# A change to a kernel

A Trainium2 kernel in raw Bass. Each change is traced through the code before it is run; then its result is given, and at the end why.

## The inputs

From the reference program:

~~~python
D_MODEL = 1024
BATCH = 1
SEQ = 512
DEPTH = 2
MEM_LEN = 256
EPS = 1e-6
ROPE_THETA = 500000.0
Q_BLOCK = 128
DIFF_HEADS = 8
DIFF_HEAD_DIM = 64
DIFF_V_DIM = 2 * DIFF_HEAD_DIM
DIFF_ROT_DIM = DIFF_HEAD_DIM // 4
DIFF_QK_WIDTH = DIFF_HEADS * 2 * DIFF_HEAD_DIM
DIFF_V_WIDTH = DIFF_HEADS * DIFF_V_DIM
DIFF_LAMBDA_STD = 0.1
MLA_HEADS = 8
MLA_Q_LORA = 512
MLA_KV_LORA = 256
MLA_NOPE_DIM = 64
MLA_ROPE_DIM = 32
MLA_V_DIM = 64
MLA_QK_DIM = MLA_NOPE_DIM + MLA_ROPE_DIM
MLA_V_WIDTH = MLA_HEADS * MLA_V_DIM
CROSS_HEADS = 4
CROSS_HEAD_DIM = 128
CROSS_WIDTH = CROSS_HEADS * CROSS_HEAD_DIM
N_BRANCHES = 3
FFN_HIDDEN = -(-8 * D_MODEL // (3 * 256)) * 256
IN_SIZES = (DIFF_QK_WIDTH, DIFF_QK_WIDTH, DIFF_V_WIDTH, MLA_Q_LORA, MLA_KV_LORA, MLA_ROPE_DIM, CROSS_WIDTH, N_BRANCHES * D_MODEL)
IN_COLS = sum(IN_SIZES)
IN_SPLIT_POINTS = tuple(sum(IN_SIZES[:j + 1]) for j in range(len(IN_SIZES) - 1))
kernel_name = "hybrid_diffattn_mla_memxattn_gated_trunk"
def setup_inputs(seed: int = 0) -> dict:
    key = jax.random.key(seed)
    ks = iter(jax.random.split(key, 32))
    def w(shape):
        return jax.random.normal(next(ks), shape, jnp.float32) * (shape[-2] ** -0.5)
    def gain(shape):
        return 1.0 + 0.02 * jax.random.normal(next(ks), shape, jnp.float32)
    x = jax.random.normal(next(ks), (BATCH, SEQ, D_MODEL), jnp.float32)
    mem = jax.random.normal(next(ks), (BATCH, MEM_LEN, D_MODEL), jnp.float32)
    offsets = jax.random.randint(next(ks), (BATCH, 1), 0, 1024, dtype=jnp.int32)
    positions = offsets + jnp.arange(SEQ, dtype=jnp.int32)[None, :]
    return {
        "x": x,
        "mem": mem,
        "positions": positions,
        "attn_norm_w": gain((DEPTH, D_MODEL)),
        "w_in": w((DEPTH, D_MODEL, IN_COLS)),
        "diff_lambda": DIFF_LAMBDA_STD * jax.random.normal(next(ks), (DEPTH, 4, DIFF_HEAD_DIM), jnp.float32),
        "diff_subln_w": gain((DEPTH, DIFF_V_DIM)),
        "w_o_diff": w((DEPTH, DIFF_V_WIDTH, D_MODEL)),
        "mla_q_norm_w": gain((DEPTH, MLA_Q_LORA)),
        "mla_w_uq": w((DEPTH, MLA_Q_LORA, MLA_HEADS * MLA_QK_DIM)),
        "mla_kv_norm_w": gain((DEPTH, MLA_KV_LORA)),
        "mla_w_ukv": w((DEPTH, MLA_KV_LORA, MLA_HEADS * (MLA_NOPE_DIM + MLA_V_DIM))),
        "w_o_mla": w((DEPTH, MLA_V_WIDTH, D_MODEL)),
        "mem_norm_w": gain((DEPTH, D_MODEL)),
        "w_mem_kv": w((DEPTH, D_MODEL, 2 * CROSS_WIDTH)),
        "w_o_cross": w((DEPTH, CROSS_WIDTH, D_MODEL)),
        "w_out": w((DEPTH, D_MODEL, D_MODEL)),
        "ffn_norm_w": gain((DEPTH, D_MODEL)),
        "w_gate_up": w((DEPTH, D_MODEL, 2 * FFN_HIDDEN)),
        "w_down": w((DEPTH, FFN_HIDDEN, D_MODEL)),
        "final_norm_w": gain((D_MODEL,)),
    }
def setup_inputs(seed=0):
    import zlib
    import numpy as np
    out = dict(_drawn_inputs(seed))
    spreads = {}
    factors = {'attn_norm_w': 2.793,
     'diff_subln_w': 4.478,
     'mla_q_norm_w': 8.0,
     'mla_kv_norm_w': 8.0,
     'mem_norm_w': 8.0,
     'ffn_norm_w': 2.901,
     'final_norm_w': 2.949}
    for name, (base, spread) in spreads.items():
        noise = np.random.default_rng([zlib.crc32(name.encode()), seed]).standard_normal(out[name].shape)
        drawn = base * np.exp(spread * noise) if base else spread * noise
        out[name] = __import__('jax').numpy.asarray(drawn.astype(out[name].dtype))
    for name, factor in factors.items():
        out[name] = (out[name] * factor).astype(out[name].dtype)
    return out
~~~

## The kernel

This version passes the check below. Parts that the changes do not touch are left out, as marked.

~~~python
import math
from contextlib import ExitStack
import numpy as np
import concourse.bass as bass
from concourse import mybir
F32 = mybir.dt.float32
F32R = mybir.dt.float32r
BF16 = mybir.dt.bfloat16
I32 = mybir.dt.int32
ACT = mybir.ActivationFunctionType
ALU = mybir.AluOpType
AX = mybir.AxisListType
P = 128
D = 1024
SEQ = 512
MEM = 256
DEPTH = 2
EPS = 1e-6
THETA = 500000.0
KD = D // P
NT = SEQ // P
NM = MEM // P
HEADS = 8
CROSS = 4
ROT_D, ROT_M = 16, 32
Q_LORA, KV_LORA = 512, 256
QT, KVT = Q_LORA // P, KV_LORA // P
FFN = 2816
FT = FFN // P
# ... lines 30 to 35 left out
LN_EXP = "natural_log_exp_and_others"
AHEAD = 3
CAUSAL = NT * (NT + 1) // 2 * P
G_ATTN, G_FFN, G_MEM, G_Q, G_KV, G_SUB, G_LAM, G_N = 0, 8, 16, 24, 28, 30, 31, 32
# ... lines 40 to 43 left out
class Tally:
    def __init__(self, sem, by, before=1, **stages):
        self.sem, self.by, self.start, total = sem, by, {}, 0
        for name, (per, steps) in stages.items():
            self.start[name] = (total, per)
            total += per * steps
        self.total, self.before = total, before
    def at(self, layer, stage, step=0, k=0):
        base, per = self.start[stage]
        return layer * self.total + step * per + (self.before + base + k)
    def index(self, layer, stage, step=0, k=0):
        base, per = self.start[stage]
        return layer * self.total + step * per + (base + k)
    def end(self, layers):
        return self.before + layers * self.total
def build_trunk(nc, x, mem, positions, attn_norm_w, w_in, diff_lambda, diff_subln_w, w_o_diff,
# ... lines 60 to 62 left out
    with ctx:
        def sem(name):
            return ctx.enter_context(nc.semaphore(name))
# ... lines 66 to 73 left out
        xT = here("xT", [P, KD, SEQ])
        h_hi = here("h_hi", [P, KD, SEQ], F32R)
        h_lo = here("h_lo", [P, KD, SEQ], F32R)
        raw = [here(f"raw{s}", [P, KD * P]) for s in range(2)]
        w_hi = [here(f"w_hi{s}", [P, KD * P], F32R) for s in range(4)]
        w_lo = [here(f"w_lo{s}", [P, KD * P], F32R) for s in range(4)]
        tables_d = here("tables_d", [P, 2, SEQ])
# ... lines 81 to 95 left out
        x_sum = here("x_sum", [P, SEQ])
        rstd_x = nc.alloc_sbuf_tensor_at("rstd_x", [P, SEQ], F32, offset=x_sum_at)
        square = here("square", [P, SEQ])
# ... lines 99 to 101 left out
        def at(name, offset, shape, dt=F32):
            return nc.alloc_sbuf_tensor_at(name, shape, dt, offset=base + offset)
        KB = 1024
        outs = at("outs", 0, [P, 16, SEQ])
        outs_lo = at("outs_lo", 0, [P, 16, SEQ], F32R)
        mem_hi = at("mem_hi", 0, [P, KD, MEM], F32R)
        mem_lo = at("mem_lo", 8 * KB, [P, KD, MEM], F32R)
        ckv_raw = at("ckv_raw", 0, [P, KVT, SEQ])
# ... lines 110 to 116 stand in the diff
        ckv_lo = at("ckv_lo", 52 * KB, [P, KVT, SEQ], F32R)
        T = 56 * KB
        p_a = at("p_a", T, [P, CAUSAL])
        p_b = at("p_b", T + 5 * KB, [P, CAUSAL])
        pt_hi = at("pt_hi", T + 10 * KB, [P, CAUSAL], F32R)
        pt_lo = at("pt_lo", T + 15 * KB, [P, CAUSAL], F32R)
        v_hi = at("v_hi", T + 20 * KB, [P, NT, P], F32R)
        v_lo = at("v_lo", T + 22 * KB, [P, NT, P], F32R)
        mv_hi = at("mv_hi", T + 24 * KB, [P, NT, P], F32R)
# ... lines 126 to 135 left out
        pair = at("pair", T + 42 * KB, [P, 2, SEQ])
# ... lines 137 to 141 left out
        hid_hi = at("hid_hi", 0, [P, FT, SEQ], F32R)
        hid_lo = at("hid_lo", 44 * KB, [P, FT, SEQ], F32R)
        sig_f = at("sig_f", 88 * KB, [P, 2, SEQ])
        gated = at("gated", 92 * KB, [P, SEQ])
        hid = at("hid", 94 * KB, [P, 2, SEQ])
# ... lines 147 to 153 stand in the diff
        lam_sum = at("lam_sum", 36 * KB, [P, DEPTH * 2])
        lam_exp = at("lam_exp", 36 * KB + 64, [P, DEPTH * 2])
        mem_ss = at("mem_ss", 36 * KB + 128, [P, NM])
        mem_rstd = at("mem_rstd", 36 * KB + 192, [P, NM])
        pos_i = at("pos_i", 36 * KB + 256, [P, NT], I32)
        pos_f = at("pos_f", 36 * KB + 320, [P, NT])
        freq = at("freq", 36 * KB + 384, [P, 24])
        ang = at("ang", 37 * KB, [P, NT, 24])
        turns = at("turns", 38 * KB, [P, NT, 24])
# ... lines 163 to 166 left out
        rope_t = at("rope_t", 44 * KB, [P, 4, NT, P])
        mem_sq = at("mem_sq", 52 * KB, [P, D])
# ... lines 169 to 173 left out
        flip = [bank("flip0"), bank("flip1")]
        att = bank("att")
        ssq = score[2]
        raw_full = [sem("raw_full0"), sem("raw_full1")]
        SLOTS = dict(C=(4, CROSS), A=(4, 1), B=(4, HEADS), E=(20, 2), F=(4, 2), G=(4, FT // 2), H=(8, 4))
        slot_hi = Tally(sem("slot_hi"), "act", **SLOTS)
# ... lines 180 to 196 left out
        xq_copied = Tally(sem("xq_copied"), "ve", C=(1, CROSS))
        v_copied = Tally(sem("v_copied"), "ve", B=(1, HEADS))
        gate_out = Tally(sem("gate_out"), "ve", E=(12, 2))
        mla_ready = Tally(sem("mla_ready"), "ve", A=(1, 1), B=(2, HEADS))
        diff_ready = Tally(sem("diff_ready"), "ve", B=(2, HEADS))
        SSQ = dict(N1=(1, 1), A=(2, 1), B=(1, HEADS), N2=(1, 1))
        ssq_full = Tally(sem("ssq_full"), "pe", **SSQ)
        ssq_read = Tally(sem("ssq_read"), "act", **SSQ)
        rms_ready = Tally(sem("rms_ready"), "act", **SSQ)
        SQ = dict(C=(1, CROSS), F=(4, 2), H=(2, 4))
        tile_ready = Tally(sem("tile_ready"), "ve", **SQ)
        sq_done = Tally(sem("sq_done"), "act", KD + 1, **SQ)
        sq_added = Tally(sem("sq_added"), "ve", KD + 1, **SQ)
        ckv_copied = Tally(sem("ckv_copied"), "ve", A=(2, 1))
        ckv_squared = Tally(sem("ckv_squared"), "act", A=(2, 1))
        a_squared = Tally(sem("a_squared"), "act", B=(1, HEADS))
        NORM = dict(A=(QT + KVT, 1), F=(4, 2), H=(2, 4))
        pair_ready = Tally(sem("pair_ready"), "ve", KD + 1, **NORM)
# ... lines 215 to 221 stand in the diff
        outs_split = Tally(sem("outs_split"), "ve", E=(16, 1))
        sig_ready = Tally(sem("sig_ready"), "act", E=(12, 2))
        od_used = Tally(sem("od_used"), "ve", E=(4, 2))
        om_used = Tally(sem("om_used"), "ve", E=(4, 2))
# ... lines 226 to 229 left out
        HID = dict(G=(2, FT // 2))
        gate_read = Tally(sem("gate_read"), "ve", **HID)
        silu_sig = Tally(sem("silu_sig"), "act", **HID)
        gate_used = Tally(sem("gate_used"), "ve", **HID)
        hid_ready = Tally(sem("hid_ready"), "ve", **HID)
# ... lines 235 to 251 stand in the diff
            vec_step,
        ]
        def start_counts(engine, by):
            for t in tallies:
                if t.by == by:
                    engine.sem_inc(t.sem, 1)
# ... lines 258 to 279 stand in the diff
                for col, src in parts:
                    n, width = src.shape[1], src.shape[2]
                    sp.dma_start(raw[s % 2][:, col:col + n * width].rearrange("p (k n) -> p k n", k=n),
                                 src).then_inc(raw_full[s % 2], 16)
# ... lines 284 to 328 left out
                            slot(l, "H", jj, 4 * e + c, (0, tiles(w_down, l, k, k + 3, jj * (2 * P) + e * P)),
                                 (3 * P, tiles(w_down, l, k + 3, k + n, jj * (2 * P) + e * P)))
                            k += n
            for s in range(AHEAD + 1):
                sp.wait_ge(slot_lo.sem, slot_lo.end(DEPTH) + s - 1)
# ... lines 334 to 341 left out
        def _(pool):
# ... lines 343 to 382 left out
        def _(pe):
# ... lines 384 to 425 left out
            def causal_flip(l, h, n, part):
# ... lines 427 to 429 left out
                fills = ((0,), (1,)) if part == 0 else ((2, 3),)
# ... lines 431 to 464 left out
            def head(l, h, n):
                if n is not None:
                    project_v(l, n)
                pe.wait_ge(diff_ready.sem, diff_ready.at(l, "B", h, 2))
                causal_scores(l, h, 1, qT, kT, slice(0, 64))
                causal_flip(l, h, 0, 0)
                if n is not None:
                    pe.wait_ge(ssq_read.sem, ssq_read.at(l, "B", h))
# ... lines 473 to 488 left out
                pe.wait_ge(diff_ready.sem, diff_ready.at(l, "B", h + 1 if n is None else n, 0 if n is None else 1))
                mm(proj[1][:, :], ones[:, :], a_sq[:, :], start=True, stop=True).then_inc(ssq_full.sem, 1)
            def cross_scores(l, i):
                pe.wait_ge(kv_copied.sem, kv_copied.at(l, "C", i, 2))
                pe.wait_ge(xq_copied.sem, xq_copied.at(l, "C", i, 1))
# ... lines 494 to 505 left out
            def cross_attend(l, i):
                pe.wait_ge(flip_read.sem, flip_read.at(l, "C", i, 4))
                pe.wait_ge(att_read.sem, att_read.at(l, "C", i))
                product([(att[:, :], v_hi[:, j, :], v_lo[:, j, :], pt_hi[:, j * SEQ:(j + 1) * SEQ], pt_lo[:, j * SEQ:(j + 1) * SEQ])
                         for j in range(NM)]).then_inc(att_full.sem, 1)
            def flip_memory(l, i):
                pe.wait_ge(kv_copied.sem, kv_copied.at(l, "C", i, 2))
                for j in range(NM):
                    b = flip_bank(l, "C", i, j)
                    nc.tensor.transpose(b[:, 0:P], vT[:, j * P:(j + 1) * P], ident[:, :]).then_inc(flip_full.sem, 1)
            def project_xq(l, i, before=None):
                unit(l, "C", i, 0, 0, (kv_copied, kv_copied.at(l, "C", i)), KD, h_rhs, before=before).then_inc(slot_done.sem, 1)
            def project_mem(l, i, s, b, free):
                unit(l, "C", i, s, b, free, KD, lambda k: (mem_hi[:, k, :], mem_lo[:, k, :]), cols=MEM).then_inc(slot_done.sem, 1)
# ... lines 520 to 542 stand in the diff
                sum_squares(l, "N1", 0, x_sum[:, :])
                pe.wait_ge(memh_lo.sem, memh_lo.at(l, "N1", 0, KD))
                project_mem(l, 0, 1, 1, (tile_ready, tile_ready.at(l, "C")))
                project_mem(l, 0, 2, 0, (xq_copied, xq_copied.at(l, "C", 0, 1)))
# ... lines 547 to 560 left out
                pe.wait_ge(sq_added.sem, sq_added.at(l, "F"))
                sum_squares(l, "A", 0, q_sum[:, :])
                cross_flip(l, i)
                unit(l, "A", 0, 1, 1, (tile_ready, tile_ready.at(l, "C", CROSS)), KD, h_rhs).then_inc(slot_done.sem, 1)
                cross_attend(l, i)
                unit(l, "A", 0, 2, 0, (ckv_copied, ckv_copied.at(l, "A", 0, 1)), 4, h_rhs, width=96, stop=False).then_inc(slot_done.sem, 1)
# ... lines 567 to 569 left out
                pe.wait_ge(mla_ready.sem, mla_ready.at(l, "B", 0))
# ... lines 571 to 574 left out
                pe.wait_ge(ssq_read.sem, ssq_read.at(l, "B", 0))
# ... lines 576 to 582 left out
                with pe.Fori(0, 2) as jj:
                    for e in range(4):
                        s = 5 * e
                        unit(l, "E", jj, s, 0, (om_used, om_used.at(l, "E", jj, e)), KD, h_rhs).then_inc(slot_done.sem, 1)
                        if e == 0:
                            pe.wait_ge(ssq_read.sem, ssq_read.at(l, "B", HEADS))
                        unit(l, "E", jj, s + 1, 1, (oc_used, oc_used.at(l, "E", jj, e)), KD, h_rhs).then_inc(slot_done.sem, 1)
                        unit(l, "E", jj, s + 2, 0, (gate_out, gate_out.at(l, "E", jj, 3 * e + 1)), KD, h_rhs).then_inc(slot_done.sem, 1)
# ... lines 591 to 609 left out
                unit(l, "G", 0, 0, 0, (tile_ready, tile_ready.at(l, "F", 1, 3)), KD, h_rhs,
                     before=lambda k: pe.wait_ge(pair_lo.sem, pair_lo.at(l, "F", 0, k + 1))).then_inc(slot_done.sem, 1)
                pe.wait_ge(sq_added.sem, sq_added.at(l, "H"))
                sum_squares(l, "N2", 0, x_sum[:, :])
                unit(l, "G", 0, 1, 1, (tile_ready, tile_ready.at(l, "H")), KD, h_rhs).then_inc(slot_done.sem, 1)
                def gate_up(t, e):
                    unit(l, "G", t, 2 * e, 0, (gate_read, gate_read.at(l, "G", t, e)), KD, h_rhs).then_inc(slot_done.sem, 1)
                    unit(l, "G", t, 2 * e + 1, 1, (hid_ready, hid_ready.at(l, "G", t, e)), KD, h_rhs).then_inc(slot_done.sem, 1)
# ... lines 618 to 626 left out
                                pe.wait_ge(gate_read.sem, gate_read.at(l, "G", FT // 2))
                            if e == 0:
                                pe.wait_ge(hid_split.sem, hid_split.at(l, "G", 0, k + n))
                            unit(l, "H", jj, 4 * e + c, e, (tile_ready, tile_ready.at(l, "H", jj, e - 1)) if c == 0 else None, n, lambda q, k=k: (hid_hi[:, k + q, :], hid_lo[:, k + q, :]),
                                 start=c == 0, stop=c == 3).then_inc(slot_done.sem, 1)
# ... lines 632 to 645 left out
        def _(act):
            sc = nc.scalar
            start_counts(act, "act")
            def copy(out, in_):
                return sc.activation(out, in_, ACT.Copy)
# ... lines 651 to 656 left out
            def exps(l, stage, step, n, k, p, scale):
                _, bias, total, _ = stat[k]
                act.wait_ge(bias_ready.sem, bias_ready.at(l, stage, step, n + 1))
                for t in range(NT):
# ... lines 661 to 665 left out
                    sc.activation(dst, src, ACT.Exp, bias=bias[:, t:t + 1], scale=scale,
                                  accum_out=total[:, t:t + 1]).then_inc(exp_done.sem, 1)
# ... lines 668 to 684 left out
            def squares(l, stage, step, k, src):
                act.wait_ge(tile_ready.sem, tile_ready.at(l, stage, step, k + 1))
                act.wait_ge(sq_added.sem, sq_added.at(l, stage, step, k))
                scale = (Q_LORA if stage == "C" else D) ** -0.5
                sc.activation(square[:, :], src, ACT.Square, scale=scale).then_inc(sq_done.sem, 1)
            def rms(l, stage, step, k, sums=ssq, r=rstd):
                act.wait_ge(ssq_full.sem, ssq_full.at(l, stage, step, k + 1))
                sc.activation(r[:, :], sums[:, :], ACT.Ln, bias=eps[:, 0:1]).then_inc(ssq_read.sem, 1)
                act.wait_ge(ssq_read.sem, ssq_read.at(l, stage, step, k + 1))
                sc.activation(r[:, :], r[:, :], ACT.Exp, scale=-0.5).then_inc(rms_ready.sem, 1)
            def pair_high(l, stage, k, dst, step=0):
                act.wait_ge(pair_ready.sem, pair_ready.at(l, stage, step, k + 1))
                copy(dst, pair[:, k % 2, :]).then_inc(pair_hi.sem, 1)
            def head(l, h, n, e):
# ... lines 699 to 716 left out
                copy(o, att[64:128, :]).then_inc(att_read.sem, 1)
# ... lines 718 to 722 left out
                act.wait_ge(ssq_full.sem, ssq_full.at(l, "B", h))
                sc.activation(a_sq[:, :], att[:, :], ACT.Square, scale=float(P) ** -0.5).then_inc(a_squared.sem, 1)
# ... lines 725 to 733 left out
            def cross_high(l, i):
                act.wait_ge(att_full.sem, att_full.at(l, "C", i))
                for j in range(NM):
                    flip_high(l, "C", i, 2 + j, pt_hi[:, j * SEQ:(j + 1) * SEQ], flip[j][:, :])
            def memory_high(l, i):
                act.wait_ge(att_full.sem, att_full.at(l, "C", i))
                for j in range(NM):
                    flip_high(l, "C", i, j, v_hi[:, j, :], flip[j][:, 0:P])
# ... lines 742 to 791 stand in the diff
                memory_high(l, 0)
                with act.Fori(0, CROSS - 1) as i:
                    cross_step(l, i)
# ... lines 795 to 797 left out
                    out_cross(l, i + 1, 1, 1, kT[:, 0:MEM], MEM)
                    split_ahead(l, "C", i + 1, 2)
                    out_cross(l, i + 1, 2, 0, vT[:, 0:MEM], MEM)
# ... lines 801 to 806 left out
                for j in range(KVT):
                    act.wait_ge(ckv_copied.sem, ckv_copied.at(l, "A", 0, j + 1))
                    sc.activation(ckv_sq[:, j, :], ckv_raw[:, j, :], ACT.Square, scale=float(KV_LORA) ** -0.5).then_inc(ckv_squared.sem, 1)
# ... lines 810 to 835 left out
                for k in range(16):
                    copy(outs_hi[:, k, :], outs[:, k, :]).then_inc(outs_split_hi.sem, 1)
                with act.Fori(0, 2) as jj:
                    for e in range(4):
                        for g in range(3):
# ... lines 841 to 843 left out
                            act.wait_ge(gate_out.sem, gate_out.at(l, "E", jj, 3 * e + g + 1))
                            sc.activation(sig[:, g, :], sig[:, g, :], ACT.Sigmoid).then_inc(sig_ready.sem, 1)
# ... lines 846 to 850 left out
                        copy(mix_hi[:, bass.ds(jj * 4 + e, 1), :].rearrange("p a n -> p (a n)"), mix[:, :]).then_inc(mix_split_hi.sem, 1)
# ... lines 852 to 862 left out
                def gate_up(t):
                    for e in range(2):
                        if e:
                            split_ahead(l, "G", t, 2)
                        act.wait_ge(gate_read.sem, gate_read.at(l, "G", t, e + 1))
                        act.wait_ge(gate_used.sem, gate_used.at(l, "G", t))
                        sc.activation(sig_f[:, e, :], gate_n[:, :], ACT.Sigmoid).then_inc(silu_sig.sem, 1)
                        split_ahead(l, "G", t, 2 * e + 1)
                        act.wait_ge(hid_ready.sem, hid_ready.at(l, "G", t, e + 1))
                        copy(hid_hi[:, bass.ds(t * 2 + e, 1), :].rearrange("p a n -> p (a n)"), hid[:, e, :]).then_inc(hid_split_hi.sem, 1)
                    split_ahead(l, "G", t, 4)
                gate_up(0)
# ... lines 875 to 880 stand in the diff
                            if e or c:
                                split_ahead(l, "H", jj, 4 * e + c)
                        if e:
                            split_ahead(l, "H", jj, 8)
                        squares(l, "H", jj, e, xT[:, bass.ds(jj * 2 + e, 1), :].rearrange("p a n -> p (a n)"))
                        pair_high(l, "H", e, h_hi[:, bass.ds(jj * 2 + e, 1), :].rearrange("p a n -> p (a n)"), jj)
            act.wait_ge(ssq_full.sem, ssq_full.end(DEPTH) + 1)
            sc.activation(rstd[:, :], ssq[:, :], ACT.Ln, bias=eps[:, 0:1]).then_inc(ssq_read.sem, 1)
            act.wait_ge(ssq_read.sem, ssq_read.end(DEPTH) + 1)
            sc.activation(rstd[:, :], rstd[:, :], ACT.Exp, scale=-0.5).then_inc(rms_ready.sem, 1)
            for n in range(1, 2 * NT, 2):
                act.wait_ge(y_flipped, n + 1)
                act.wait_ge(y_copied, n)
                copy(y_out[:, n // 2, 512:1024], flip[1][:, :]).then_inc(y_copied, 1)
        @block.vector
        def _(ve):
# ... lines 897 to 901 left out
            def end(stage):
                assert state["n"] == vec_step.start[stage][1], (stage, state["n"])
# ... lines 904 to 917 left out
            def maxima(l, stage, step, n, k, scale):
                top, bias, _, _ = stat[k]
# ... lines 920 to 929 left out
                v.tensor_scalar(bias[:, :], top[:, :], -scale, None, ALU.mult).then_inc(bias_ready.sem, 1)
            def invert(l, stage, step, n, k):
                _, _, total, inv = stat[k]
# ... lines 933 to 939 left out
            def flip_low(l, stage, step, k, dst, src, hi):
                ve.wait_ge(flip_hi.sem, flip_hi.at(l, stage, step, k + 1))
                v.tensor_tensor(dst, src, hi.bitcast(F32), ALU.subtract).then_inc(flip_read.sem, 1)
# ... lines 943 to 985 left out
            def head(l, h, n):
# ... lines 987 to 1013 left out
                ve.wait_ge(rms_ready.sem, rms_ready.at(l, "B", h, 1))
                v.scalar_tensor_tensor(one(outs, h), att[:, :], gl[:, G_SUB:G_SUB + 1], rstd[:, :], ALU.mult, ALU.mult).then_inc(att_read.sem, 1)
                end("B" if n is not None else "L")
            def cross_prob(l, i):
                maxima(l, "C", i, 0, "m", CROSS_SCALE)
                invert(l, "C", i, 0, "m")
                normalise(p_a, stat["m"][3], lambda t: t * MEM, lambda t: MEM).then_inc(prob_ready.sem, 1)
# ... lines 1021 to 1030 left out
            def out_xq(l, i):
                ve.wait_ge(slot_done.sem, slot_done.at(l, "C", i, 1))
                v.tensor_tensor(qT[:, :], proj[0][:, :], rstd_x[:, :], ALU.mult).then_inc(xq_copied.sem, 1)
            def out_v(l, h):
                ve.wait_ge(slot_done.sem, slot_done.at(l, "B", h, 1))
                v.tensor_tensor(vT[:, :], proj[0][:, :], rstd_x[:, :], ALU.mult).then_inc(v_copied.sem, 1)
            def out_cq(l, i):
                ve.wait_ge(slot_done.sem, slot_done.at(l, "C", i, 4))
                v.tensor_tensor(one(cq_raw, i), proj[1][:, :], rstd_x[:, :], ALU.mult).then_inc(tile_ready.sem, 1)
                add_square(l, "C", i, 0, q_sum)
            def out_residual(l, stage, step, k, s, b, tile, gain=None):
                ve.wait_ge(slot_done.sem, slot_done.at(l, stage, step, s))
                v.tensor_tensor(one(xT, tile), one(xT, tile), proj[b][:, :], ALU.add).then_inc(tile_ready.sem, 1)
                if gain is not None:
                    ve.wait_ge(tile_ready.sem, tile_ready.at(l, stage, step, k + 1))
                    ve.wait_ge(pair_lo.sem, pair_lo.at(l, stage, step, k - 1))
                    v.tensor_scalar(pair[:, k % 2, :], one(xT, tile), gains[:, bass.ds(tile + gain, 1)], None, ALU.mult).then_inc(pair_ready.sem, 1)
                add_square(l, stage, step, k, x_sum)
                if gain is not None:
                    ve.wait_ge(pair_hi.sem, pair_hi.at(l, stage, step, k + 1))
                    v.tensor_tensor(one(h_lo, tile), pair[:, k % 2, :], one(h_hi, tile).bitcast(F32), ALU.subtract).then_inc(pair_lo.sem, 1)
            pre = [0]
            def now(ins):
                pre[0] += 1
                ins.then_inc(pre_chain, 1)
                ve.wait_ge(pre_chain, pre[0])
# ... lines 1057 to 1065 stand in the diff
            magic = 1.5 * 2 ** 23
            now(v.tensor_scalar(turns[:, :, :], ang[:, :, :], 1 / (2 * math.pi), magic, ALU.mult, ALU.add))
            now(v.tensor_scalar(turns[:, :, :], turns[:, :, :], -magic, None, ALU.add))
            c1 = 6.28125
            c2 = float(np.float32(math.floor((2 * math.pi - c1) * 2 ** 20) / 2 ** 20))
            c3 = 2 * math.pi - c1 - c2
            for c in (c1, c2, c3):
                now(v.scalar_tensor_tensor(ang[:, :, :], turns[:, :, :], -c, ang[:, :, :], ALU.mult, ALU.add))
            v.tensor_scalar(ang[:, :, :], ang[:, :, :], 3.1415925, -3.1415925, ALU.min, ALU.max).then_inc(pre_vec, 1)
            ve.wait_ge(in_lam, 16)
            pairs = lam_in[:, :, :, :].rearrange("p l (a b) d -> p (l a) b d", b=2)
            now(v.tensor_tensor(lam_prod[:, :, :], pairs[:, :, 0, :], pairs[:, :, 1, :], ALU.mult))
# ... lines 1078 to 1103 stand in the diff
            for c0, half, f0, kind in ((0, 8, 0, 0), (64, 8, 0, 0), (64, 16, 8, 2)):
                f = slice(f0, f0 + half)
                a, b = slice(c0, c0 + half), slice(c0 + half, c0 + 2 * half)
                v.tensor_copy(rope_t[:, kind, :, a], cos_t[:, :, f])
                v.tensor_copy(rope_t[:, kind, :, b], cos_t[:, :, f])
# ... lines 1109 to 1116 stand in the diff
                lam = gains[:, l * G_N + G_LAM:l * G_N + G_LAM + 1]
                now(v.tensor_tensor(lam, lam_exp[:, 2 * l + 1:2 * l + 2], lam_exp[:, 2 * l:2 * l + 1], ALU.subtract))
# ... lines 1119 to 1125 stand in the diff
                ve.wait_ge(gl_ready.sem, gl_ready.at(l, "N1", 0, 1))
                for k in range(KD):
                    ve.wait_ge(memh_hi.sem, memh_hi.at(l, "N1", 0, k + 1))
                    v.scalar_tensor_tensor(mem_lo[:, k, :], mem_n[:, k, :], gl[:, G_MEM + k:G_MEM + k + 1],
                                           mem_hi[:, k, :].bitcast(F32), ALU.mult, ALU.subtract).then_inc(memh_lo.sem, 1)
                rms(l, "N1", 0)
                newton(rstd_x)
# ... lines 1133 to 1139 stand in the diff
                memory_low(l, 0)
                with ve.Fori(0, CROSS - 1) as i:
                    begin(l, "C", i)
                    cross_prob(l, i)
# ... lines 1144 to 1154 left out
                def out_ckv(j):
                    ve.wait_ge(slot_done.sem, slot_done.at(l, "A", 0, j + 1))
                    v.tensor_tensor(ckv_raw[:, j, :], proj[j][:, :], rstd_x[:, :], ALU.mult).then_inc(ckv_copied.sem, 1)
# ... lines 1158 to 1165 left out
                v.tensor_tensor(mkT[64:96, :], mkT[64:96, :], rstd_x[64:96, :], ALU.mult).then_inc(mla_ready.sem, 1)
                ve.wait_ge(mla_ready.sem, mla_ready.at(l, "A", 0, 1))
# ... lines 1168 to 1184 left out
                for k in range(16):
                    ve.wait_ge(outs_split_hi.sem, outs_split_hi.at(l, "E", 0, k + 1))
                    v.tensor_tensor(outs_lo[:, k, :], outs[:, k, :], outs_hi[:, k, :].bitcast(F32), ALU.subtract).then_inc(outs_split.sem, 1)
                with ve.Fori(0, 2) as jj:
                    begin(l, "E", jj)
                    for e in range(4):
                        ve.wait_ge(mix_ready.sem, mix_ready.at(l, "E", jj, e))
                        for g in range(3):
                            ve.wait_ge(slot_done.sem, slot_done.at(l, "E", jj, 5 * e + g + 1))
                            v.tensor_tensor(sig[:, g, :], proj[g % 2][:, :], rstd_x[:, :], ALU.mult).then_inc(gate_out.sem, 1)
# ... lines 1195 to 1222 left out
                        ve.wait_ge(slot_done.sem, slot_done.at(l, "G", t, 2 * e + 1))
                        ve.wait_ge(gate_used.sem, gate_used.at(l, "G", t, e))
                        v.tensor_tensor(gate_n[:, :], proj[0][:, :], rstd[:, :], ALU.mult).then_inc(gate_read.sem, 1)
                        ve.wait_ge(silu_sig.sem, silu_sig.at(l, "G", t, e + 1))
                        ve.wait_ge(hid_split.sem, hid_split.at(l, "G", t, e))
                        v.tensor_tensor(gated[:, :], gate_n[:, :], sig_f[:, e, :], ALU.mult).then_inc(gate_used.sem, 1)
                        ve.wait_ge(gate_used.sem, gate_used.at(l, "G", t, e + 1))
                        chain(v.tensor_tensor(gated[:, :], gated[:, :], rstd[:, :], ALU.mult))
                        ve.wait_ge(slot_done.sem, slot_done.at(l, "G", t, 2 * e + 2))
                        v.tensor_tensor(hid[:, e, :], proj[1][:, :], gated[:, :], ALU.mult).then_inc(hid_ready.sem, 1)
                        ve.wait_ge(hid_split_hi.sem, hid_split_hi.at(l, "G", t, e + 1))
# ... lines 1234 to 1250 left out
def kernel(**inputs):
# ... lines 1252 to 1258 left out
    for name in names:
        a = np.ascontiguousarray(inputs[name])
        arrays[f"in_{name}"] = a
        args.append(nc.dram_tensor(f"in_{name}", a.shape, mybir.dt.from_np(a.dtype), kind="ExternalInput").ap())
    args.append(nc.dram_tensor("out", (1, SEQ, D), F32, kind="ExternalOutput").ap())
    args.append(nc.dram_tensor("mem_scratch", (P, KD, MEM), F32, kind="Internal").ap())
    args.append(nc.dram_tensor("table_scratch", (P, 2, SEQ), F32, kind="Internal").ap())
# ... lines 1266 to 1268 left out
~~~

## The check

Each version is built for the chip and then run in the instruction-level simulator with its race detector on. The run must end, and the outputs must be finite and agree with the reference within bounds. A version can fail by a data race, a semaphore race, a deadlock, NaN or inf, wrong values, a read of memory that it has not written, or a refusal by the build. The simulator fills memory that was never written with NaN and refuses most reads of bytes that still belong to an earlier tile.

## Change 1, to the kernel above

~~~diff
--- before.py
+++ after.py
@@ -110,7 +110,7 @@
         ckv_sq = at("ckv_sq", 4 * KB, [P, KVT, SEQ])
         cq_raw = at("cq_raw", 16 * KB, [P, QT, SEQ])
         q_sum = nc.alloc_sbuf_tensor_at("q_sum", [P, SEQ], F32, offset=rstd_at)
-        mem_n = at("mem_n", 32 * KB, [P, KD, MEM])
+        mem_n = at("mem_n", 88 * KB, [P, KD, MEM])
         cq_hi = at("cq_hi", 32 * KB, [P, QT, SEQ], F32R)
         cq_lo = at("cq_lo", 40 * KB, [P, QT, SEQ], F32R)
         ckv_hi = at("ckv_hi", 48 * KB, [P, KVT, SEQ], F32R)
@@ -147,7 +147,6 @@
         gate_n = at("gate_n", 98 * KB, [P, SEQ])
         x_in = at("x_in", 0, [P, NT, D])
         mem_in = at("mem_in", 16 * KB, [P, NM, D])
-        mem_t = at("mem_t", 24 * KB, [P, KD, MEM])
         gain_rows = at("gain_rows", 32 * KB, [P, P])
         lam_in = at("lam_in", 33 * KB, [P, DEPTH, 4, 64])
         lam_prod = at("lam_prod", 35 * KB, [P, DEPTH * 2, 64])
@@ -215,7 +214,7 @@
         pair_hi = Tally(sem("pair_hi"), "act", KD + 1, **NORM)
         pair_lo = Tally(sem("pair_lo"), "ve", KD + 1, **NORM)
         gl_ready = Tally(sem("gl_ready"), "ve", N1=(1, 1))
-        mem_loaded = Tally(sem("mem_loaded"), "dma", 0, N1=(32, 1))
+        mem_loaded = Tally(sem("mem_loaded"), "act", H=(32, 1))
         memh_hi = Tally(sem("memh_hi"), "act", N1=(KD, 1))
         memh_lo = Tally(sem("memh_lo"), "ve", N1=(KD, 1))
         outs_split_hi = Tally(sem("outs_split_hi"), "act", E=(16, 1))
@@ -235,17 +234,18 @@
         hid_split_hi = Tally(sem("hid_split_hi"), "act", **HID)
         hid_split = Tally(sem("hid_split"), "ve", **HID)
         const_step, const_ready = sem("const_step"), sem("const_ready")
-        in_gain, in_x, in_mem, in_pos, in_lam = (sem(n) for n in ("in_gain", "in_x", "in_mem", "in_pos", "in_lam"))
+        in_gain, in_mem, in_pos, in_lam = (sem(n) for n in ("in_gain", "in_mem", "in_pos", "in_lam"))
+        in_x = [sem("in_x0"), sem("in_x1")]
         pre_full, pre_read, pre_act = sem("pre_full"), sem("pre_read"), sem("pre_act")
         pre_chain = sem("pre_chain")
-        pre_vec, mem_stored, mem_scaled, rope_ready = (sem(n) for n in ("pre_vec", "mem_stored", "mem_scaled", "rope_ready"))
+        pre_vec, mem_stored, mem_scaled, rope_ready, x_copied = (sem(n) for n in ("pre_vec", "mem_stored", "mem_scaled", "rope_ready", "x_copied"))
         y_ready, y_flipped, y_copied, stored = sem("y_ready"), sem("y_flipped"), sem("y_copied"), sem("stored")
         vec_step = Tally(sem("vec_step"), "ve", N1=(5, 1), C=(2, CROSS), A=(3, 1), P=(7, 1), B=(14, HEADS - 1), L=(7, 1),
                          E=(4, 2), N2=(4, 1), G=(2, FT // 2))
         tallies = [
             sq_done, sq_added, slot_hi, slot_done, mq_done, om_done, score_full, bias_ready,
             exp_done, prob_ready, flip_full, flip_hi, flip_read, att_full, att_read, kv_copied,
-            mla_ready, diff_ready, xq_copied, v_copied, gate_out, ssq_full, ssq_read, rms_ready, tile_ready, ckv_copied,
+            mla_ready, diff_ready, mem_loaded, xq_copied, v_copied, gate_out, ssq_full, ssq_read, rms_ready, tile_ready, ckv_copied,
             ckv_squared, a_squared, pair_ready, pair_hi, pair_lo, gl_ready, memh_hi, memh_lo,
             outs_split_hi, outs_split, sig_ready, od_used, om_used, oc_used, mix_ready,
             mix_split_hi, mix_split, gate_read, silu_sig, gate_used, hid_ready, hid_split_hi, hid_split,
@@ -258,22 +258,11 @@
         block = ctx.enter_context(nc.Block())
         @block.sync
         def _(sp):
-            for t in range(NT):
-                sp.dma_start(x_in[:, t, :], x[0, t * P:(t + 1) * P, :]).then_inc(in_x, 16)
-            for t in range(NM):
-                sp.dma_start(mem_in[:, t, :], mem[0, t * P:(t + 1) * P, :]).then_inc(in_mem, 16)
-            sp.wait_ge(const_ready, 1)
-            for l in range(DEPTH):
-                for row, w, n in ((G_ATTN, attn_norm_w, KD), (G_FFN, ffn_norm_w, KD), (G_MEM, mem_norm_w, KD),
-                                  (G_Q, mla_q_norm_w, QT), (G_KV, mla_kv_norm_w, KVT), (G_SUB, diff_subln_w, 1)):
-                    sp.dma_start(gain_rows[l * G_N + row:l * G_N + row + n, :],
-                                 w[l, :].rearrange("(k p) -> k p", p=P)).then_inc(in_gain, 16)
-            sp.dma_start(gain_rows[DEPTH * G_N:DEPTH * G_N + KD, :],
-                         final_norm_w.rearrange("(k p) -> k p", p=P)).then_inc(in_gain, 16)
-            sp.dma_start(pos_i[:, :], positions[0, :].rearrange("(t p) -> p t", p=P),
-                         allow_slow_non_contiguous=True).then_inc(in_pos, 16)
-            sp.dma_start(lam_in[:, :, :, :].rearrange("p l a d -> p (l a d)"),
-                         diff_lambda.rearrange("l a d -> (l a d)").partition_broadcast(P)).then_inc(in_lam, 16)
+            xv = x[0, :, :].rearrange("(t p) d -> p t d", p=P)
+            for half in range(2):
+                c = slice(half * (D // 2), (half + 1) * (D // 2))
+                sp.dma_start(x_in[:, :, c], xv[:, :, c]).then_inc(in_x[half], 16)
+            sp.dma_start(mem_in[:, :, :], mem[0, :, :].rearrange("(t p) d -> p t d", p=P)).then_inc(in_mem, 16)
             def slot(l, stage, step, s, *parts):
                 sp.wait_ge(slot_lo.sem, slot_lo.at(l, stage, step, s - 1))
                 assert len(parts) == 2
@@ -520,23 +509,26 @@
             def project_cq(l, i):
                 unit(l, "C", i, 3, 1, (kv_copied, kv_copied.at(l, "C", i, 1)), KD, h_rhs).then_inc(slot_done.sem, 1)
             fills = []
-            fills.append((lambda: pe.wait_ge(in_gain, 16 * (6 * DEPTH + 1)), [(0, gain_rows[:, :])]))
+            fills.append(((in_gain, 16 * (6 * DEPTH + 1)), [(0, gain_rows[:, :])], [(pre_read, 1)]))
             for k in range(KD):
-                fills.append((lambda: pe.wait_ge(in_x, 16 * NT), [(t, x_in[:, t, k * P:(k + 1) * P]) for t in range(NT)]))
+                fills.append(((in_x[k // (KD // 2)], 16), [(t, x_in[:, t, k * P:(k + 1) * P]) for t in range(NT)],
+                              [(x_copied, k + 1)]))
+            for kind in range(4):
+                fills.append(((rope_ready, 1), [(t, rope_t[:, kind, t, :]) for t in range(NT)], [(pre_read, 2 + kind)]))
             for f in range(KD // 2):
-                fills.append((lambda: pe.wait_ge(mem_scaled, NM),
-                              [(2 * e + t, mem_in[:, t, (2 * f + e) * P:(2 * f + e + 1) * P]) for e in range(2) for t in range(NM)]))
-            for kind in range(4):
-                fills.append((lambda: pe.wait_ge(rope_ready, 1), [(t, rope_t[:, kind, t, :]) for t in range(NT)]))
+                fills.append(((mem_scaled, NM),
+                              [(2 * e + t, mem_in[:, t, (2 * f + e) * P:(2 * f + e + 1) * P]) for e in range(2) for t in range(NM)],
+                              [(pre_read, 6 + f)]))
             pe.wait_ge(const_ready, 2)
-            for n, (wait, blocks) in enumerate(fills):
-                wait()
+            for n, ((loaded, count), blocks, _) in enumerate(fills):
+                pe.wait_ge(loaded, count)
                 if n >= 2:
-                    pe.wait_ge(pre_read, n - 1)
+                    for reader, reads in fills[n - 2][2]:
+                        pe.wait_ge(reader, reads)
                 for c, src in blocks:
                     ins = nc.tensor.transpose(flip[n % 2][:, c * P:(c + 1) * P], src, ident[:, :])
                 ins.then_inc(pre_full, 1)
-            pe.wait_ge(pre_read, len(fills))
+            pe.wait_ge(pre_read, 5 + KD // 2)
             with pe.Fori(0, DEPTH) as l:
                 project_xq(l, 0, before=lambda k: pe.wait_ge(pair_lo.sem, pair_lo.at(l, "A", 0, k + 1 - KD)))
                 pe.wait_ge(sq_added.sem, sq_added.at(l, "C"))
@@ -742,50 +734,61 @@
             def out_cross(l, i, s, b, dst, cols):
                 act.wait_ge(slot_done.sem, slot_done.at(l, "C", i, s + 1))
                 copy(dst, proj[b][:, 0:cols]).then_inc(kv_copied.sem, 1)
+            act.dma_start(pos_i[:, :], positions[0, :].rearrange("(t p) -> p t", p=P),
+                          allow_slow_non_contiguous=True).then_inc(in_pos, 16)
+            act.dma_start(lam_in[:, :, :, :].rearrange("p l a d -> p (l a d)"),
+                          diff_lambda.rearrange("l a d -> (l a d)").partition_broadcast(P)).then_inc(in_lam, 16)
+            act.wait_ge(const_ready, 1)
+            for l in range(DEPTH):
+                for row, w, n in ((G_ATTN, attn_norm_w, KD), (G_FFN, ffn_norm_w, KD), (G_MEM, mem_norm_w, KD),
+                                  (G_Q, mla_q_norm_w, QT), (G_KV, mla_kv_norm_w, KVT), (G_SUB, diff_subln_w, 1)):
+                    act.dma_start(gain_rows[l * G_N + row:l * G_N + row + n, :],
+                                  w[l, :].rearrange("(k p) -> k p", p=P)).then_inc(in_gain, 16)
+            act.dma_start(gain_rows[DEPTH * G_N:DEPTH * G_N + KD, :],
+                          final_norm_w.rearrange("(k p) -> k p", p=P)).then_inc(in_gain, 16)
             act.wait_ge(const_ready, 2)
-            act.wait_ge(in_mem, 16 * NM)
-            for t in range(NM):
-                if t:
-                    act.wait_ge(pre_act, t)
-                sc.activation(mem_sq[:, :], mem_in[:, t, :], ACT.Square, scale=float(D) ** -0.5,
-                              accum_out=mem_ss[:, t:t + 1]).then_inc(pre_act, 1)
             act.wait_ge(pre_vec, 1)
             sc.activation(sin_t[:, :, :], ang[:, :, :], ACT.Sin)
             sc.activation(half_t[:, :, :], ang[:, :, :], ACT.Sin, scale=0.5).then_inc(pre_act, 1)
             act.wait_ge(pre_vec, 2)
             sc.preload_act_table_set(LN_EXP)
             sc.activation(lam_exp[:, :], lam_sum[:, :], ACT.Exp).then_inc(pre_act, 1)
+            def first_slot(s):
+                act.wait_ge(raw_full[s % 2], 32 * (s // 2 + 1))
+                copy(w_hi[s][:, :], raw[s % 2][:, :]).then_inc(slot_hi.sem, 1)
             for k in range(KD):
-                act.wait_ge(pre_read, k + 2)
+                act.wait_ge(pre_full, k + 2)
+                copy(xT[:, k, :], flip[(1 + k) % 2][:, :]).then_inc(x_copied, 1)
+                act.wait_ge(x_copied, k + 1)
                 act.wait_ge(sq_added.sem, k + 1)
                 sc.activation(square[:, :], xT[:, k, :], ACT.Square, scale=float(D) ** -0.5).then_inc(sq_done.sem, 1)
                 act.wait_ge(pair_ready.sem, k + 2)
                 copy(h_hi[:, k, :], pair[:, k % 2, :]).then_inc(pair_hi.sem, 1)
+            act.wait_ge(in_mem, 16)
+            for t in range(NM):
+                act.wait_ge(pre_act, 2 + t)
+                sc.activation(mem_sq[:, :], mem_in[:, t, :], ACT.Square, scale=float(D) ** -0.5,
+                              accum_out=mem_ss[:, t:t + 1]).then_inc(pre_act, 1)
             act.wait_ge(pre_act, NM + 2)
             sc.activation(mem_rstd[:, :], mem_ss[:, :], ACT.Ln, bias=eps[:, 0:1]).then_inc(pre_act, 1)
             act.wait_ge(pre_act, NM + 3)
             sc.activation(mem_rstd[:, :], mem_rstd[:, :], ACT.Exp, scale=-0.5).then_inc(pre_act, 1)
             for s in range(AHEAD + 1):
-                act.wait_ge(raw_full[s % 2], 32 * (s // 2 + 1))
-                copy(w_hi[s][:, :], raw[s % 2][:, :]).then_inc(slot_hi.sem, 1)
-            act.wait_ge(pre_read, 1 + KD + KD // 2)
-            act.dma_start(mem_scratch[:, :, :], mem_t[:, :, :]).then_inc(mem_stored, 16)
-            act.wait_ge(pre_read, 1 + KD + KD // 2 + 4)
+                first_slot(s)
+            act.wait_ge(pre_read, 5 + KD // 2)
+            act.dma_start(mem_scratch[:, :, :], mem_n[:, :, :]).then_inc(mem_stored, 16)
             act.dma_start(table_scratch[:, :, :], tables_d[:, :, :]).then_inc(mem_stored, 16)
             with act.Fori(0, DEPTH) as l:
-                act.wait_ge(mem_stored, 32)
                 act.wait_ge(slot_done.sem, slot_done.at(l, "C"))
-                act.dma_start(mem_n[:, :, :], mem_scratch[:, :, :]).then_inc(mem_loaded.sem, 16)
-                act.dma_start(tables_d[:, :, :], table_scratch[:, :, :]).then_inc(mem_loaded.sem, 16)
-                sc.preload_act_table_set(LN_EXP)
                 act.wait_ge(gl_ready.sem, gl_ready.at(l, "N1", 0, 1))
-                act.wait_ge(mem_loaded.sem, mem_loaded.at(l, "N1", 0, 32))
+                act.wait_ge(mem_loaded.sem, mem_loaded.at(l, "H"))
                 for k in range(KD):
                     sc.activation(mem_hi[:, k, :], mem_n[:, k, :], ACT.Copy, scale=gl[:, G_MEM + k:G_MEM + k + 1]).then_inc(memh_hi.sem, 1)
                 rms(l, "N1", 0, 0, r=rstd_x)
                 split_ahead(l, "C", 0, 1)
                 out_cross(l, 0, 1, 1, kT[:, 0:MEM], MEM)
                 split_ahead(l, "C", 0, 2)
+                act.wait_ge(mem_stored, 32)
                 out_cross(l, 0, 2, 0, vT[:, 0:MEM], MEM)
                 split_ahead(l, "C", 0, 3)
                 squares(l, "C", 0, 0, cq_raw[:, 0, :])
@@ -875,6 +878,9 @@
                 with act.Fori(0, FT // 2 - 1) as t:
                     gate_up(t + 1)
                 sc.preload_act_table_set(LN_EXP)
+                act.wait_ge(hid_split.sem, hid_split.at(l, "G", FT // 2))
+                act.dma_start(mem_n[:, :, :], mem_scratch[:, :, :]).then_inc(mem_loaded.sem, 16)
+                act.dma_start(tables_d[:, :, :], table_scratch[:, :, :]).then_inc(mem_loaded.sem, 16)
                 with act.Fori(0, 4) as jj:
                     for e in range(2):
                         for c in range(4):
@@ -1057,9 +1063,9 @@
             def fill(n, dst, cols=512):
                 ve.wait_ge(pre_full, n + 1)
                 v.tensor_copy(dst, flip[n % 2][:, 0:cols]).then_inc(pre_read, 1)
-            ve.wait_ge(const_ready, 2)
             ve.wait_ge(in_pos, 16)
             now(v.tensor_copy(pos_f[:, :], pos_i[:, :]))
+            ve.wait_ge(const_ready, 2)
             for t in range(NT):
                 ins = v.tensor_scalar(ang[:, t, :], freq[:, :], pos_f[:, t:t + 1], None, ALU.mult)
             now(ins)
@@ -1078,26 +1084,22 @@
             v.tensor_reduce(lam_sum[:, :], lam_prod[:, :, :], AX.X, ALU.add).then_inc(pre_vec, 1)
             ve.wait_ge(pre_full, 1)
             v.tensor_copy(gains[:, :], flip[0][:, 0:P]).then_inc(pre_read, 1)
+            ve.wait_ge(pre_read, 1)
+            def x_low(k):
+                ve.wait_ge(pair_hi.sem, k + 2)
+                v.tensor_tensor(h_lo[:, k, :], pair[:, k % 2, :], h_hi[:, k, :].bitcast(F32), ALU.subtract).then_inc(pair_lo.sem, 1)
+                ve.wait_ge(sq_done.sem, k + 2)
+                ve.wait_ge(sq_added.sem, k + 1)
+                v.tensor_tensor(x_sum[:, :], x_sum[:, :], square[:, :], ALU.add).then_inc(sq_added.sem, 1)
             for k in range(KD):
-                fill(1 + k, xT[:, k, :])
-                ve.wait_ge(pre_read, k + 2)
+                ve.wait_ge(x_copied, k + 1)
                 if k >= 2:
                     ve.wait_ge(pair_lo.sem, k)
                 v.tensor_scalar(pair[:, k % 2, :], xT[:, k, :], gains[:, k:k + 1], None, ALU.mult).then_inc(pair_ready.sem, 1)
                 if k:
-                    ve.wait_ge(sq_done.sem, k + 1)
-                    v.tensor_tensor(x_sum[:, :], x_sum[:, :], square[:, :], ALU.add).then_inc(sq_added.sem, 1)
-                    ve.wait_ge(sq_added.sem, k + 1)
-                ve.wait_ge(pair_hi.sem, k + 2)
-                v.tensor_tensor(h_lo[:, k, :], pair[:, k % 2, :], h_hi[:, k, :].bitcast(F32), ALU.subtract).then_inc(pair_lo.sem, 1)
-            ve.wait_ge(sq_done.sem, KD + 1)
-            v.tensor_tensor(x_sum[:, :], x_sum[:, :], square[:, :], ALU.add).then_inc(sq_added.sem, 1)
-            ve.wait_ge(pre_act, NM + 4)
-            for t in range(NM):
-                v.tensor_scalar(mem_in[:, t, :], mem_in[:, t, :], mem_rstd[:, t:t + 1], None, ALU.mult).then_inc(mem_scaled, 1)
-            for f in range(KD // 2):
-                fill(1 + KD + f, mem_t[:, 2 * f:2 * f + 2, :].rearrange("p k n -> p (k n)"))
-            ve.wait_ge(pre_act, NM + 1)
+                    x_low(k - 1)
+            x_low(KD - 1)
+            ve.wait_ge(pre_act, 1)
             now(v.tensor_tensor(cos_t[:, :, :], half_t[:, :, :], half_t[:, :, :], ALU.mult))
             v.tensor_scalar(neg_t[:, :, :], sin_t[:, :, :], -1.0, None, ALU.mult)
             now(v.tensor_scalar(cos_t[:, :, :], cos_t[:, :, :], -2.0, 1.0, ALU.mult, ALU.add))
@@ -1109,8 +1111,7 @@
                 v.tensor_copy(rope_t[:, kind + 1, :, a], neg_t[:, :, f])
                 ins = v.tensor_copy(rope_t[:, kind + 1, :, b], sin_t[:, :, f])
             ins.then_inc(rope_ready, 1)
-            ve.wait_ge(pre_act, NM + 2)
-            ve.wait_ge(pre_read, 1)
+            ve.wait_ge(pre_act, 2)
             for l in range(DEPTH):
                 lam_init = 0.8 - 0.6 * math.exp(-0.3 * l)
                 sub = gains[:, l * G_N + G_SUB:l * G_N + G_SUB + 1]
@@ -1119,7 +1120,12 @@
                 v.tensor_scalar(lam, lam, -lam_init, None, ALU.add)
                 now(v.tensor_scalar(sub, sub, 1.0 - lam_init, None, ALU.mult))
             for kind, t in enumerate((cos_d, sin_d, cos_m, sin_m)):
-                fill(1 + KD + KD // 2 + kind, t[:, :])
+                fill(1 + KD + kind, t[:, :])
+            ve.wait_ge(pre_act, NM + 4)
+            for t in range(NM):
+                v.tensor_scalar(mem_in[:, t, :], mem_in[:, t, :], mem_rstd[:, t:t + 1], None, ALU.mult).then_inc(mem_scaled, 1)
+            for f in range(KD // 2):
+                fill(1 + KD + 4 + f, mem_n[:, 2 * f:2 * f + 2, :].rearrange("p k n -> p (k n)"))
             with ve.Fori(0, DEPTH) as l:
                 begin(l, "N1")
                 v.tensor_copy(gl[:, :], gains[:, bass.ds(l * G_N, G_N)]).then_inc(gl_ready.sem, 1)
@@ -1133,7 +1139,8 @@
                 chain(v.memset(q_sum[:, :], 0.0))
                 end("N1")
                 out_xq(l, 0)
-                ve.wait_ge(mem_loaded.sem, mem_loaded.at(l, "N1", 0, 32))
+                ve.wait_ge(mem_loaded.sem, mem_loaded.at(l, "H"))
+                ve.wait_ge(mem_stored, 32)
                 v.tensor_tensor(cos_d, cos_d, rstd_x[:, :], ALU.mult)
                 v.tensor_tensor(sin_d, sin_d, rstd_x[:, :], ALU.mult)
                 out_cq(l, 0)
~~~

### Trace

1. The hunks, in order.
 - `mem_n` moves from 32 KB to 88 KB ([P, 8, 256] F32, 8 KB, so 88..96 KB).
 - `mem_t` is gone.
 - `mem_loaded` becomes `"act", H=(32, 1)`, with the default `before` of 1.
 - `in_x` splits in two, and `x_copied` is new.
 - `mem_loaded` joins `tallies`.
 - SP loads x in two column halves and mem in one DMA. The small loads move to ACT.
 - PE `fills` are reordered (gains, 8 x, 4 tables, 4 mem), with per-fill readers.
 - The ACT prologue copies x from `flip` to `xT`, and does the mem squares later.
 - The scratch store now reads `mem_n`. The layer-head reload and one table preload go.
 - The reload moves in front of H.
 - On the vector engine, `const_ready` is waited for later, `x_low` is staggered, and the mem fills come last.
 - The vector waits on `mem_loaded.at(l, "H")` and `mem_stored`.

2. Input loads. `xv[:, :, c]` is [128, 4, 512], matching `x_in[:, :, c]`. Each half signals its own semaphore by 16. PE fill k waits `in_x[k // 4]` for 16: k = 0..3 read columns 0..511 and k = 4..7 read 512..1023. The mem DMA gives 16, and ACT waits 16. The 13 gain DMAs give 208, the value `16 * (6 * DEPTH + 1)` waited for. ACT waits `const_ready` 1 before writing `gain_rows`, as SP did. `pos_f` reads only `pos_i`, after `in_pos`; `const_ready` 2 still precedes the read of `freq`. ACT may issue DMAs by hardware descriptor generation. This closes.

3. PE and the flip banks. Fill numbers: gains 0, x 1..8, tables 9..12, mem 13..16.
 - n=2 reuses flip0 after `pre_read` 1.
 - n=3 reuses flip1 after `x_copied` 1.
 - n=9 needs `x_copied` 7, n=10 needs 8.
 - n=11 needs `pre_read` 2, n=13 needs 4, n=15 needs 6.
 - The end waits for 5 + 4 = 9.

 The vector increments `pre_read` once for gains, four times for tables and four for mem: 9. ACT waits `pre_full` k+2 and reads `flip[(1 + k) % 2]`, which is the bank of fill 1+k. The vector's `fill(9 + kind)` and `fill(13 + f)` also match. No bank is rewritten before its reader has counted.

4. Can the x loop deadlock? `sq_added`, `sq_done`, `pair_ready`, `pair_hi` and `pair_lo` start at 1.
 - k=0: ACT copies, `x_copied` = 1, square, `sq_done` = 2. The vector writes pair 0, `pair_ready` = 2. ACT splits, `pair_hi` = 2.
 - k=1: ACT copies first (`x_copied` = 2), then waits `sq_added` 2. The vector passes `x_copied` 2, writes pair 1, then `x_low(0)` waits `pair_hi` 2, `sq_done` 2 and `sq_added` 1, and gives `sq_added` = 2. ACT continues.
 - k=4: the vector needs `pair_lo` 4, that is 1 plus `x_low` 0..2, and `x_low(2)` ran in trip 3. Pair slot 0 was last used by k=2, so its reuse is ordered.
 - End: `x_low(7)` waits `pair_hi` 9 and `sq_done` 9, both given by ACT's k=7.

 Final counts are 9, equal to `before = KD + 1`. The add into `x_sum` waits for the previous add. No cycle exists.

5. Are `gains` and `xT` visible to the new readers? The vector has `ve.wait_ge(pre_read, 1)` before using gains as a scalar, which covers the same-engine hazard the Trainium skill's Vector page warns of. ACT waits `x_copied` k+1 before squaring its own copy; the vector waits the same. Later residual writes to `xT` follow those waits.

6. `pre_act`. The Sin pair gives 1 and lambda Exp gives 2. The mem squares wait 2 and 3, and give 3 and 4. Ln waits 4 and gives 5; Exp waits 5 and gives 6. The vector waits 1 for cosines, 2 for lambda, and NM + 4 = 6 before scaling `mem_in`. `mem_scaled` reaches 2, PE's threshold. Vector order is x loop, ropes (`rope_ready`), lambda, tables, mem; PE's fill order agrees. ACT reaches the mem squares right after its x loop, needing only `in_mem`. This closes.

7. Prologue use of 88..96 KB. The vector writes `mem_n` by fills of 512 columns, two k each, while PE puts block 2e+t at its place, so k and memory tokens are in the right order. `x_in` (0..16), `mem_in` (16..24), `rope_t` (44..52) and `mem_sq` (52..56) are apart, and `pair` begins at 98 KB. ACT waits `pre_read` 9 before the store and the first `mem_hi`. The vector's reads for `mem_lo` wait `memh_hi`.

8. Can something overwrite `mem_n` while the store reads it in layer 0? In the layer loop `mem_stored` 32 is waited for only before `out_cross(l, 0, 2, ...)` on ACT and after `out_xq` on the vector. `qT` and `kT` are written earlier, and their offsets are in the omitted lines 126 to 135. The printed neighbours leave T+26..T+42 KB for several tiles while `mem_n` is T+32..T+40, so the overlap cannot be decided. The wait before the `vT` write protects that one. `tables_d` is multiplied only after the vector's `mem_stored` 32. As for the split's own readers, PE's `project_mem` waits `memh_lo` KD, so `kT` and `vT` come after both engines' reads of `mem_n`.

9. The reload in front of H. `hid_split.at(l, "G", 11)` is 22 splits past the layer base. Before the last split, the vector has consumed `sig_f` (88..92), `gated` (92..94) and `hid` (94..98), and ACT's reads of `hid` precede `hid_split_hi`. `hid_lo` ends at 44 + 44 = 88 KB exactly. H uses `pair` at 98..102 KB, outside. `tables_d` is last read in attention. The scratch was stored, since ACT waited `mem_stored` 32 earlier in the layer.

10. `mem_loaded` counts. `start_counts(act, "act")` gives 1. Layer 0 waits 1; layer 0's two DMAs bring 33; layer 1 waits 1*32 + 1 = 33, which is the full sum, so no partial completion can meet it. Layer 1's own DMAs are issued after both waiters passed. The Trainium skill's DMA page says a DMA semaphore must be 0 at first DMA use and waited for in multiples of 16. Here it is 1 and 33. That page shows no mechanism by which the additive increments would miscount, but a refusal cannot be excluded from it.

11. The last layer reloads too, with no later wait. Its targets are 88..96 KB and `tables_d`. The place of `y_out` and the final tiles is omitted, so a clash there cannot be shown.

12. The removed preload. The prologue calls `preload_act_table_set(LN_EXP)` after its Sin pair, and each layer preloads it again after G's Sigmoid, before H. Copy, Square, Ln and Exp at the next layer head therefore meet that set. Removing the head preload leaves no Sigmoid or Sin set active.

13. Weighing. The printed counts, banks and data orders all close. The riskiest new access is the H-time DMA into `mem_n` at 88 KB, closed by `act.wait_ge(hid_split.sem, hid_split.at(l, "G", FT // 2))`. Remaining doubts are the omitted `qT`/`kT` offsets, the unwaited final reload, and a DMA semaphore starting at 1. None yields a demonstrated fault, so a pass is the forecast; a race would be the next likeliest result.

Verdict before the run: it passes the check (chance of passing: 73 in 100).

### Result

The version failed with a semaphore race.

~~~text
SemaphoreRace: The program ends on core 0 but no engine of the core is ordered after these semaphore increments. Wait for each on core 0 before the program ends (a plain Pool drain also waits for Pool's own DMAs):
  semaphore $135 mem_loaded: Activation (I-5693) (incremented it to 49), Activation (I-5694) (incremented it to 65)
~~~

## Trying a fix

Step 11 names it: the last layer's reload has no later wait. The message's two Activation increments are that layer's DMAs, to 49 and 65, above layer 0's 33. Nothing waits beyond 33, so ACT needs a wait for `mem_loaded.end(DEPTH)`, 1 + 2 * 32 = 65, after the loop.

~~~diff
--- before.py
+++ after.py
@@ -891,4 +891,5 @@
                         squares(l, "H", jj, e, xT[:, bass.ds(jj * 2 + e, 1), :].rearrange("p a n -> p (a n)"))
                         pair_high(l, "H", e, h_hi[:, bass.ds(jj * 2 + e, 1), :].rearrange("p a n -> p (a n)"), jj)
+            act.wait_ge(mem_loaded.sem, mem_loaded.end(DEPTH))
             act.wait_ge(ssq_full.sem, ssq_full.end(DEPTH) + 1)
             sc.activation(rstd[:, :], ssq[:, :], ACT.Ln, bias=eps[:, 0:1]).then_inc(ssq_read.sem, 1)
~~~

The value 65 is the full sum of the start count and four DMAs, so it orders ACT after both reported increments. Both DMAs are already issued, so the wait cannot deadlock. It also precedes the final `rms_ready` increment. The message lists no other semaphore; the remaining risk is a wrong value that the earlier failure hid, and no printed line points to one. Chance of passing: 93 in 100.

The patched version passed the check.

The run confirms that one ACT wait for 65 removes the semaphore race and that nothing else fails the check; the patched version was not run on a chip. It cures the fault, since both last transfers now complete before the final norm. What it gives up is their overlap with that norm: a later ACT wait would also order them before the end. The last reload, which nothing reads, stays.

## Why change 1 failed

The deciding rule comes from the message: every increment made by a DMA needs an engine ordered after it before the program ends. Before the change the reload stood at the layer head, and that same layer's wait covered it, up to 64 in layer 1. The Trainium skill's DMA page says that the full count means the data has landed. No run here shows whether a chip would be harmed by the missing wait.

The trace in hindsight. Step 11 went wrong. It wrote "The last layer reloads too, with no later wait", which is the fault, and then asked only whether the target bytes clash with `y_out`. It took an unconsumed DMA to matter only through its data and did not test the semaphore against the end of the program. Step 10 had the start and the per-layer 32, but stopped at 33 because the later DMAs could not disturb the two waiters. It did not carry the sum to the end. The printed code has waits that use `end(DEPTH)`, such as `act.wait_ge(ssq_full.sem, ssq_full.end(DEPTH) + 1)`, but none of them was on `mem_loaded`.

Step 10 also left a refusal open over a DMA semaphore that starts at 1; the patched version passes with that start, which settles the build and simulator only. Step 13 listed the unwaited reload as a doubt instead of following it, and its statement that the printed counts all close is false: `mem_loaded` ends at 65 and is waited for only up to 33.

To carry over. When a DMA is moved from before its consumer in a loop to a prefetch for the next trip, compare the final semaphore total with the largest value waited for: some engine must be ordered after the last trip's prefetch before the program ends, for instance by a wait for its full count (a plain Pool drain also waits for Pool's own DMAs), or that prefetch must not be issued.
